# A change to a kernel

A Trainium2 kernel in Tile. Each change is traced through the code before it is run; then its result is given, and at the end why.

## The inputs

From the reference program:

~~~python
D_MODEL = 2048
BATCH = 1
SEQ = 256
DEPTH = 1
CHUNK = 64
NORM_EPS = 1e-6
GDN_HEADS = 8
GDN_HEAD_DIM = 128
GDN_WIDTH = GDN_HEADS * GDN_HEAD_DIM
GDN_CONV = 4
ATT_HEADS = 8
ATT_HEAD_DIM = 128
ATT_WIDTH = ATT_HEADS * ATT_HEAD_DIM
ATT_LEFT_CHUNKS = 8
BAND = (ATT_LEFT_CHUNKS + 1) * CHUNK
REL_MAX = 256
REL_SIZE = REL_MAX + CHUNK
D_FF = 5504
IN_SPLIT = (GDN_WIDTH, GDN_WIDTH, GDN_WIDTH, GDN_WIDTH, GDN_HEADS, GDN_HEADS,
            ATT_WIDTH, ATT_WIDTH, ATT_WIDTH, D_MODEL, D_MODEL)
IN_WIDTH = sum(IN_SPLIT)
kernel_name = "hybrid_gdn_chunkattn_macaron_block"
_drawn_inputs = setup_inputs
def setup_inputs(seed: int = 0) -> dict:
    key = jax.random.key(seed)
    ks = jax.random.split(key, 24)
    f32 = jnp.float32
    L = DEPTH
    nrm = lambda k, shape, fan_in: jax.random.normal(k, shape, f32) * (fan_in ** -0.5)
    gain = lambda k, shape: 1.0 + 0.02 * jax.random.normal(k, shape, f32)
    dt = jnp.exp(jax.random.uniform(ks[8], (L, GDN_HEADS), f32, math.log(1e-3), math.log(1e-1)))
    return {
        "x": jax.random.normal(ks[0], (BATCH, SEQ, D_MODEL), f32),
        "ffn1_norm": gain(ks[1], (L, D_MODEL)),
        "ffn1_w_gate": nrm(ks[2], (L, D_MODEL, D_FF), D_MODEL),
        "ffn1_w_up": nrm(ks[3], (L, D_MODEL, D_FF), D_MODEL),
        "ffn1_w_down": nrm(ks[4], (L, D_FF, D_MODEL), D_FF),
        "mix_norm": gain(ks[5], (L, D_MODEL)),
        "w_in": nrm(ks[6], (L, D_MODEL, IN_WIDTH), D_MODEL),
        "gdn_conv": nrm(ks[7], (L, GDN_CONV, 3 * GDN_WIDTH), GDN_CONV),
        "gdn_A_log": jnp.log(jax.random.uniform(ks[9], (L, GDN_HEADS), f32, 1.0, 16.0)),
        "gdn_dt_bias": dt + jnp.log(-jnp.expm1(-dt)),
        "gdn_out_norm": gain(ks[10], (L, GDN_HEAD_DIM)),
        "att_q_norm": gain(ks[11], (L, ATT_HEAD_DIM)),
        "att_k_norm": gain(ks[12], (L, ATT_HEAD_DIM)),
        "att_rel_bias": 0.1 * jax.random.normal(ks[13], (L, ATT_HEADS, REL_SIZE), f32),
        "w_branch_gdn": nrm(ks[14], (L, GDN_WIDTH, D_MODEL), GDN_WIDTH),
        "w_branch_att": nrm(ks[15], (L, ATT_WIDTH, D_MODEL), ATT_WIDTH),
        "w_out": nrm(ks[16], (L, D_MODEL, D_MODEL), D_MODEL),
        "ffn2_norm": gain(ks[17], (L, D_MODEL)),
        "ffn2_w_gate": nrm(ks[18], (L, D_MODEL, D_FF), D_MODEL),
        "ffn2_w_up": nrm(ks[19], (L, D_MODEL, D_FF), D_MODEL),
        "ffn2_w_down": nrm(ks[20], (L, D_FF, D_MODEL), D_FF),
    }
def setup_inputs(seed=0):
    import zlib
    import numpy as np
    out = dict(_drawn_inputs(seed))
    spreads = {}
    factors = {'ffn1_norm': 5.903,
     'mix_norm': 5.132,
     'gdn_out_norm': 8.0,
     'att_q_norm': 8.0,
     'att_k_norm': 8.0,
     'att_rel_bias': 29.238,
     'ffn2_norm': 22.304}
    for name, (base, spread) in spreads.items():
        noise = np.random.default_rng([zlib.crc32(name.encode()), seed]).standard_normal(out[name].shape)
        drawn = base * np.exp(spread * noise) if base else spread * noise
        out[name] = __import__('jax').numpy.asarray(drawn.astype(out[name].dtype))
    for name, factor in factors.items():
        out[name] = (out[name] * factor).astype(out[name].dtype)
    return out
~~~

## The kernel

This version passes the check below. Parts that the changes do not touch are left out, as marked.

~~~python
from collections import deque
from contextlib import ExitStack
from itertools import chain
import numpy as np
import concourse.bass as bass
import concourse.tile as tile
from concourse import mybir
from concourse._compat import with_exitstack
F32 = mybir.dt.float32
F32R = mybir.dt.float32r
AF = mybir.ActivationFunctionType
ALU = mybir.AluOpType
AX = mybir.AxisListType
P = 128
T = 256
D = 2048
KD = D // P
FF = 5504
KF = FF // P
H = 8
W = H * P
EPS = 1e-6
BIG = 1e30
NB = 22
NH = 2
FAST = (0, 2, 4)
FOUR = (0, 2, 4, 6)
DOWN = (2, 4, 6)
MIX = (0, 2, 4, 6)
SECOND = (1, 3, 0, 2, 4, 5, 6, 7)
DEEP = (2, 3, 5, 6)
LAST = {"1": (1, 3), "2": (1, 3, 4)}
TAIL = {"1": ((0, 1, 2, 3, 4, 5), (0, 1, 5, 3, 4, 2)), "2": ((0, 1, 2, 3, 4, 5), (0, 5, 1, 3, 4, 2))}
APART = (0, 1, 2, 4, 3, 7, 5, 6)
FIRST = (1, 0, 3, 2, 5, 4, 7, 6)
QUAD = {2: (0, 0), 3: (1, 0), 4: (0, 1), 8: (1, 1)}
BY_GROUP = {("1", 1): FAST[:2], ("1", 2): FOUR}
STAND = (3, 4, 6, 7)
GATE = (1, 3, 0, 2, 5, 4, 6, 7)
CHUNKS = ((0, 4), (4, 8), (8, 11))
B32 = 32
ZG = (352, 352, 336)
@with_exitstack
def block_kernel(ctx: ExitStack, tc: tile.TileContext, a: dict, out: bass.AP):
    nc = tc.nc
    PS = bass.MemoryType.PSUM
    cp = ctx.enter_context(tc.tile_pool(name="const", bufs=1))
    hp = ctx.enter_context(tc.tile_pool(name="heap", bufs=NB))
    tp = ctx.enter_context(tc.tile_pool(name="tmp", bufs=2))
    sp = ctx.enter_context(tc.tile_pool(name="small", bufs=1))
    dp = ctx.enter_context(tc.tile_pool(name="dram", bufs=1, space=bass.MemoryType.DRAM))
    accp = ctx.enter_context(tc.tile_pool(name="acc", bufs=4, space=PS))
    corep = ctx.enter_context(tc.tile_pool(name="core", bufs=4, space=PS))
    def heap(shape, dt, name):
        return hp.tile(shape, dt, tag="h", name=name)
    def half_tile(shape, dt, name):
        return hp.tile(shape, dt, tag="q", name=name, bufs=NH)
    def acc_bank(name):
        return accp.tile([P, 512], F32, tag="acc", name=name)
    def core_bank(name):
        return corep.tile([P, 512], F32, tag="core", name=name)
    def f32(ap):
        return ap.bitcast(F32)
    vec = cp.tile([P, a["vec"].shape[1]], F32, name="vec")
    nc.scalar.dma_start(vec, a["vec"])
    warm = cp.tile([P, 1], F32, name="warm")
    nc.vector.memset(warm, 0.0)
    nc.scalar.activation(warm, warm, AF.Square)
    xT = [heap([P, 8, T], F32, f"xT{b}") for b in range(2)]
    xd = [[dp.tile([P, 512], F32, name=f"xd{d}{t}") for t in range(2)] for d in range(4)]
    def load_x(k, n):
        nc.sync.dma_start(xT[k // 8][:, k % 8 : k % 8 + n, :], a["x"][:, k : k + n, :])
    zero = tp.tile([P, 512], mybir.dt.bfloat16, name="zero", tag="w", bufs=8)
    nc.vector.memset(zero, 0.0)
    idle_bank = core_bank("idle")
    for i in range(9):
        nc.tensor.matmul(idle_bank, zero[:, :P], zero, start=True, stop=True)
    cst = cp.tile([P, 6, P], F32, name="cst")
    ident, upper, lower, m_lo, m_up, ones = (cst[:, i, :] for i in range(6))
    hd = cp.tile([P, 2, H], F32, name="hd")
    vcol = lambda i: vec[:, i : i + 1]
    V_N = (0, KD, 2 * KD)
    V_CONV = 3 * KD
    V_QN, V_KN, V_ON = (V_CONV + 96 + i for i in range(3))
    def rsqrt(dst, v, n, nm):
        s = tp.tile([P, 32], F32, name=f"rs_s{nm}", tag="su", bufs=4)[:, :n]
        r = tp.tile([P, 32], F32, name=f"rs_r{nm}", tag="su", bufs=4)[:, :n]
        nc.scalar.activation(s, v, AF.Sqrt)
        nc.vector.reciprocal(r, s)
        nc.vector.tensor_mul(s, r, r)
        nc.vector.tensor_mul(s, s, v)
        nc.vector.tensor_scalar(s, s, -0.5, 1.5, op0=ALU.mult, op1=ALU.add)
        nc.vector.tensor_mul(dst, r, s)
    later = deque()
    def after(n, fn):
        later.append([n, fn])
    def tick():
        for job in later:
            job[0] -= 1
        while later and later[0][0] <= 0:
            later.popleft()[1]()
    def flush():
        while later:
            later.popleft()[1]()
    def split_to(hi, lo, src):
        nc.scalar.copy(hi, src)
        nc.vector.tensor_sub(lo, src, f32(hi))
    def turn(src, n, name):
        for c0 in range(0, n, 2):
            ps = core_bank(f"{name}_{c0}")
            m = min(2, n - c0)
            for c in range(m):
                for t in range(2):
                    nc.tensor.transpose(
                        ps[:, c * T + t * P : c * T + (t + 1) * P], src(t)[:, (c0 + c) * P : (c0 + c + 1) * P], ident
                    )
            yield c0, m, ps[:, : m * T].rearrange("p (c t) -> p c t", c=m)
    def act_sums(a, s):
        a0, a1, b0, b1 = a
        nc.vector.tensor_add(s[:, 0], a1, b1)
        nc.vector.tensor_sub(s[:, 1], s[:, 0], a0)
        nc.vector.tensor_sub(s[:, 2], a0, a1)
        nc.vector.tensor_sub(s[:, 3], b0, s[:, 1])
    class Xr:
        def __init__(self, nm, wi, fast=()):
            self.nm, self.wi, self.fast = nm, wi, fast
            self.blk, self.half = {}, None
            self.acc = sp.tile([P, 2, 4], F32, name=f"ssq{nm}", tag="ssq", bufs=2)
            self.rn = sp.tile([P, 2], F32, name=f"rn{nm}", tag="rn", bufs=2)
            self.half_rn = sp.tile([P, 2], F32, name=f"rh{nm}", tag="rh", bufs=2)
        def place(self, j):
            if j in self.fast:
                self.blk[j] = heap([P, 2, 8, P], F32R, f"xf{self.nm}_{j}")
            elif self.half is None:
                self.half = heap([P, 2, 2, 4, P], F32R, f"xr{self.nm}_{j}")
                self.blk[j] = self.half[:, 0]
            else:
                self.blk[j], self.half = self.half[:, 1], None
            return self.blk[j]
        def w(self, j, i):
            return vcol(V_N[self.wi] + 2 * j + i)
        def plain(self, j, src, later=None):
            for _ in self.plain_steps(j, src, later):
                pass
        def plain_steps(self, j, src, later=None):
            b = self.place(j)
            for i in range(2):
                hi, lo = (b[:, s, 2 * i : 2 * i + 2, :].rearrange("p t x -> p (t x)") for s in range(2))
                high = nc.scalar.activation(hi, src(i), AF.Copy, scale=self.w(j, i))
                low = lambda i=i, hi=hi, lo=lo: nc.vector.scalar_tensor_tensor(
                    lo, src(i), self.w(j, i), f32(hi), op0=ALU.mult, op1=ALU.subtract
                )
                later.append(low) if later is not None else low()
                yield high
        def scale(self, j, src, a):
            for i in range(2):
                nc.scalar.activation(
                    a[:, 2 * i : 2 * i + 2, :].rearrange("p t x -> p (t x)"), src(i), AF.Copy, scale=self.w(j, i)
                )
        def more(self, j, src, blocks=slice(4, 8)):
            a, s = (wide(f"x{x}{self.nm}{j}").rearrange("p (b x) -> p b x", x=P) for x in "as")
            self.scale(j, src, a)
            act_sums([a[:, b] for b in range(4)], s)
            for b, v in ((0, a), (4, s)):
                if b >= blocks.start:
                    split_to(self.blk[j][:, 0, b : b + 4], self.blk[j][:, 1, b : b + 4], v)
        def add(self, j, src):
            if j in self.fast:
                self.place(j)
                self.more(j, src, slice(0, 8))
            else:
                self.plain(j, src)
        def turn(self, g, xs):
            for c0, m, ps in turn(lambda t: xs[t], 4, f"xt{self.nm}{g}"):
                self.add(2 * g + c0 // 2, lambda i: ps[:, i, :])
        def square(self, g, xs, room=None):
            for t in range(2):
                sq = wide(f"sq{self.nm}_{g}{t}") if room is None else room[:, t]
                nc.scalar.activation(sq, xs[t], AF.Square, accum_out=self.acc[:, t, g : g + 1])
        def finish(self):
            v = sp.tile([P, 2], F32, name=f"nv{self.nm}", tag="nv", bufs=2)
            nc.vector.reduce_sum(v, self.acc, axis=AX.X)
            nc.vector.tensor_scalar(v, v, 1.0 / D, EPS, op0=ALU.mult, op1=ALU.add)
            rsqrt(self.rn, v, 2, f"n{self.nm}")
            if self.fast:
                nc.vector.tensor_scalar_mul(self.half_rn, self.rn, 0.5)
                nc.scalar.activation(warm, self.rn[:, 0:1], AF.Silu)
        def sums_of(self, j, i):
            return [self.blk[j][:, s, i] for s in range(2)]
        def more_again(self, pairs):
            sums = {}
            for i, j in enumerate(pairs):
                if i % 2 == 0:
                    tile = heap([P, 2, 2, 4, P], F32R, f"xm{self.nm}{j}_{taken[0]}")
                sums[j] = tile[:, i % 2]
            def make(j):
                a, s = (wide(f"m{x}{self.nm}{j}").rearrange("p (b x) -> p b x", x=P) for x in "as")
                nc.vector.tensor_add(a, f32(self.blk[j][:, 0]), f32(self.blk[j][:, 1]))
                act_sums([a[:, b] for b in range(4)], s)
                split_to(sums[j][:, 0], sums[j][:, 1], s)
            for i, j in enumerate(pairs):
                after(2 + 2 * i, lambda j=j: make(j))
            return lambda j, b: self.sums_of(j, b) if b < 4 else [sums[j][:, s, b - 4] for s in range(2)]
        def st(self, k, t):
            return self.sums_of(k // 2, 2 * (k % 2) + t)
    def quads(blk):
        return lambda k, t: [blk[k // 4][:, k % 4, s, t * P : (t + 1) * P] for s in range(2)]
    def t_pieces(src, c0, nt, k0, k1, order=None):
        for k in order or range(k0, k1, 2):
            e = min(k + 2, k1)
            yield src[c0 : c0 + nt, :, k * P : e * P].rearrange("c p x -> p c x"), nt, e - k
    def n_pieces(src, n, kt):
        per = 1024 // n
        for k in range(0, kt, per):
            e = min(k + per, kt)
            yield src[:, k * n : e * n], n, e - k
    FG = [(c, min(4, KF - c)) for c in range(0, KF, 4)]
    def fast_pairs(f, i):
        if f == "1" and i == 0:
            return ()
        if (f, i) in BY_GROUP:
            return BY_GROUP[f, i]
        return FOUR if i + (f == "1") and any(a0 <= i < a0 + 2 for a0, _ in CHUNKS) else FAST
    def pairs_of(f, i):
        return range(KD // 2) if i else FIRST if f == "1" else SECOND
    def down_pairs(f, a1):
        return DEEP if a1 < len(FG) else LAST[f]
    def down_order(f, a1, d):
        if a1 == len(FG):
            return TAIL[f][d // 2]
        return range(KD // 2) if d else APART
    def plan():
        for f in "12":
            for a0, a1 in CHUNKS:
                for i in range(a0, a1):
                    c, m = FG[i]
                    js = pairs_of(f, i)
                    gu = zip(*(t_pieces(a[w + f], c, m, 0, KD, [2 * j for j in js]) for w in ("wg", "wu")))
                    for j, p in zip(js, gu):
                        yield j in fast_pairs(f, i), p
                k0, k1 = FG[a0][0], sum(FG[a1 - 1])
                cols = lambda d, js=None: t_pieces(a["wd" + f], 4 * d, 4, k0, k1, js and [k0 + 2 * j for j in js])
                for d in (0, 2):
                    js = down_order(f, a1, d)
                    yield from sevens(cols(d, js), cols(d + 1, js), down_pairs(f, a1), js)
            if f == "2":
                return
            yield from mixing()
    def twos(pieces):
        for p in pieces:
            yield False, (p, next(pieces))
    def sevens(one, two, fast=DOWN, pairs=range(KD // 2)):
        for j, pieces in zip(pairs, zip(one, two)):
            yield j in fast, pieces
# ... lines 255 to 279 left out
    PREP, LOAD = 5, 2
    depth = [LOAD]
    def by_k(w, k):
        return w.rearrange("p (c k x) -> p c k x", k=2, x=P)[:, :, k, :]
    def load():
# ... lines 285 to 290 left out
        for at, (src, n, kk) in enumerate(pieces):
# ... lines 292 to 304 left out
        if i == 9:
            nc.sync.dma_start(cst[:, 1:], a["cst"][:, 1:])
        loaded.append((i, fast, pieces, raw))
    def begin():
        while len(loaded) < 1 + depth[0] and len(loaded) < left[0]:
            load()
        left[0] -= 1
        with ExitStack() as order:
            for ins in copied:
                order.enter_context(tc.issue_after(ins))
            if loaded[0][0] - 1 in range(1, 8):
                order.enter_context(tc.issue_after(casts[loaded[0][0] - 1].ins))
            split(*loaded.popleft())
            copied.clear()
    def split(i, fast, pieces, raw):
        if i in (2, 3, 5, 6, 7, 8):
            j = FIRST[i if i < 4 else i - 1]
            xr1.plain(j, pair_of_x(j), lows)
        if not fast:
            out = []
# ... lines 325 to 330 left out
            if i < 2:
                todo = [tuple(by_k(w[:, at], k) for w in (*hl, raw)) for at in range(2) for k in range(2)]
            x_first = xr1.plain_steps(FIRST[0], pair_of_x(FIRST[0])) if i == 0 else iter(())
            scaled = None
            for hi, lo, src in todo:
                with ExitStack() as order:
                    if scaled:
                        order.enter_context(tc.issue_after(scaled.ins))
                    casts[i] = nc.scalar.copy(hi, src)
                    if i == 0:
                        nc.vector.tensor_sub(lo, src, f32(hi))
# ... lines 342 to 344 left out
            for at, (src, n, kk) in enumerate(pieces):
# ... lines 346 to 349 left out
                else:
                    cols = [[w[:, at, j * n : (j + 1) * n] for j in range(kk)] for w in hl]
                out.append((1, (*cols, n), i))
            begun.append((todo, out))
            return
        tiled = len(pieces[0][0].shape) == 3
# ... lines 356 to 359 left out
        def by_row(w):
            if tiled:
                return w.rearrange("p b (c k x) -> p b k c x", k=2, x=P)
            return w.rearrange("p b (k n) -> p b k n", k=2)
        col = lambda w: w.rearrange("p (c x) -> p c x", x=P) if tiled else w
        R = by_row(raw[:, :, : 2 * n])
        S = s.rearrange("p b (c x) -> p b c x", x=P) if tiled else s
# ... lines 367 to 373 left out
        casts[i] = nc.scalar.copy(sh, s)
        parts.append((sh, sl, s))
        k = by_row(w1)
        w11, w21 = ([k[:, s, b] for s in range(2)] for b in range(2))
# ... lines 378 to 380 left out
        if i == 8:
            prods = [prods[at] for at in (0, 2, 3, 5, 1, 4, 6)]
        begun.append((parts, [(4, prods, i)]))
    begun, casts, subs, lows, copied = deque(), {}, {}, deque(), []
    taken = [0]
    def prepare():
        if not begun or (taken[0] and left[0]):
            begin()
        if len(begun) == 1 and taken[0] and left[0]:
            begin()
        todo, out = begun.popleft()
        for hi, lo, src in todo:
            last = subs[out[0][2]] = nc.vector.tensor_sub(lo, src, f32(hi))
        if lows:
            with tc.issue_after(last.ins):
                while lows:
                    lows.popleft()()
        ready.extend(out)
    left = [sum(1 for _ in plan())]
    def take_weights():
        tick()
        while sum(c for c, *_ in ready) <= min(PREP, taken[0]) and (left[0] or begun):
            prepare()
        taken[0] += 1
        _, piece, now[0] = ready.popleft()
        return piece
    now = [0]
    def behind_next():
        order = ExitStack()
        for found in (casts, subs):
            if now[0] + 1 in found:
                order.enter_context(tc.issue_after(found[now[0] + 1].ins))
        return order
    def run(gen):
        for _ in gen:
            pass
    def weave(core, fill):
        while True:
            with behind_next():
                n = next(core, None)
            if n is None:
                return
            for _ in range(n):
                next(fill, None)
    def product(dst, act, wt, start, stop):
        (ah, al), (wh, wl) = act, wt
        dst = dst[:, : int(np.prod(wh.shape[1:]))]
        if len(wh.shape) == 3:
            dst = dst.rearrange("p (c x) -> p c x", x=P)
        nc.tensor.matmul(dst, ah, wh, start=start, stop=False)
        nc.tensor.matmul(dst, ah, wl, start=False, stop=False)
        return nc.tensor.matmul(dst, al, wh, start=False, stop=stop)
    def gemm(pss, kt, st, n):
        run(gemm_steps(pss, kt, st, n))
    def gemm_steps(pss, kt, st, n):
        k = 0
        while k < kt:
            wh, wl, m = take_weights()
            assert m == n, (m, n)
            for w in zip(wh, wl):
                for t in range(2):
                    product(pss[t], st(k, t), w, k == 0, k == kt - 1)
                k += 1
            if k < kt:
                yield
    def pair(name):
        return [acc_bank(f"{name}{t}") for t in range(2)]
    def wide(name, n=512):
        return tp.tile([P, 512], F32, name=name, tag="w", bufs=8)[:, :n]
    def seven(nm, n, fast, act, jobs=(), feed=None, pairs=range(KD // 2), out=None, base=None, kt=KD, late=None, acc=(1, 2, 3, 4)):
# ... lines 451 to 456 left out
        def add(b, act, wt):
            if b not in banks:
                banks[b] = (acc_bank if b in (QUAD if late else acc) else core_bank)(f"p{nm}_{b}")[:, :n]
            done[b] += 1
            last = product(banks[b], act, wt, done[b] == 1, done[b] == size[b])
            if out and b in out and done[b] == size[b]:
                e = wide(f"e{nm}_{b}", n)
                nc.scalar.copy(e, banks[b])
                spare[b] = e
            return last
        ev, spare = {}, {}
        idle, last = 0, None
        for at_pair, j in enumerate(pairs):
# ... lines 470 to 475 left out
            else:
                for s in range(2):
                    wh, wl, _ = take_weights()
                    if feed and s == 0:
                        with ExitStack() as order:
                            if last:
                                order.enter_context(tc.issue_after(last.ins))
                            feed(at_pair)
                    final = late if at_pair == len(pairs) - 1 else None
                    kw = list(enumerate(zip(wh, wl)))
                    if not final:
                        for k, w in kw:
                            with ExitStack() as order:
                                if feed and at_pair < 2 and last:
                                    order.enter_context(tc.issue_after(last.ins))
                                for t in range(2):
                                    last = add((2, 4, 3, 8)[2 * s + t], act(j, 2 * k + t), w)
                        if nm == "wo2" and s == 0 and at_pair == len(pairs) - 1:
                            for b in (2, 4):
                                nc.vector.tensor_add(ev[b], banks[b], ev[b])
# ... lines 496 to 502 left out
                    else:
                        for t, b in enumerate((3, 8)):
                            final[1 + t](ev)
                            if b == 8 and len(final) > 3:
                                cols = lambda w, x: [h[:, 2 * x : 2 * x + 2] for h in w]
                                for k, w in kw:
                                    product(banks[b][:, :T], act(j, 2 * k + t), cols(w, 0), False, k == 1)
                                nc.vector.tensor_add(ev[b], banks[b], ev[b])
                                final[3](0, 0, 4, ev)
                                rest = core_bank("rest")[:, :T]
                                for k, w in kw:
                                    product(rest, act(j, 2 * k + t), cols(w, 1), k == 0, k == 1)
# ... lines 515 to 521 left out
                    idle += 1
                    if idle > 3 and jobs and j > max(fast, default=-1):
                        jobs.popleft()()
                    while at_pair == KD // 2 - 1 and s == 1 and jobs:
                        jobs.popleft()()
            if fast and j == fast[-1]:
                idle = 1
                g0, u0, g1, u1 = (wide(f"e{nm}_{x}", n) for x in range(4))
                nc.scalar.copy(g0, banks[1])
                nc.vector.tensor_add(u0, banks[6], g0)
                nc.vector.tensor_add(g1, banks[7], u0)
                nc.vector.tensor_add(u1, banks[5], g1)
                nc.vector.tensor_add(u0, banks[5], u0)
                ev = {2: g0, 3: u0, 4: g1, 8: u1}
                if base:
                    for b, x in base.items():
                        nc.vector.tensor_add(ev[b], x, ev[b])
        if out:
            for b, put in out.items():
                put(ev[b])
                put(spare[b])
            return None
        if not fast:
            return banks
        for b in () if late else (3, 8) if nm == "wo2" else (2, 3, 4, 8):
            nc.vector.tensor_add(ev[b], banks[b], ev[b])
        return ev
    def gate_up(nm, f, i, xr, jobs, feed):
        c, m = FG[i]
        n, fast = m * P, fast_pairs(f, i)
        acc = (1, 2, 3, 8) if f == "2" and i == 0 else (1, 2, 3, 4)
        src = seven(f"f{nm}_{c}", n, fast, xr.sums_of, jobs, feed, pairs_of(f, i), acc=acc)
        if not fast:
            banks = src
            src = {b: wide(f"e{nm}_{c}_{b}", n) for b in QUAD}
            for b in QUAD:
                (nc.scalar.copy if b % 4 else nc.vector.tensor_copy)(src[b], banks[b])
            feed(8)
        gs = [src[b] for b in (2, 4)]
        us = [src[b] for b in (3, 8)]
        def gated():
            for t in range(2):
                nc.scalar.activation(gs[t], src[(2, 4)[t]], AF.Silu, scale=xr.rn[:, t : t + 1])
            for t in range(2):
                nc.vector.scalar_tensor_tensor(
                    us[t], src[(3, 8)[t]], xr.half_rn[:, t : t + 1], gs[t], op0=ALU.mult, op1=ALU.mult
                )
        if fast:
            gated()
        else:
            after(4, gated)
        return us
    def bank_sums(ps, more, nm):
        s = wide(f"s{nm}").rearrange("p (b x) -> p b x", x=P)
        b = ps.rearrange("p c (t x) -> p (c t) x", x=P)
        nc.scalar.copy(s[:, 2], b[:, 1])
        act_sums([b[:, 0], s[:, 2], b[:, 2], b[:, 3]], s)
        split_to(more[:, 0], more[:, 1], s)
    def residual(d, nm):
        xs = heap([P, 4, 512], F32, f"res{nm}_{d}")
        base = {}
        for i, (b, (dd, t)) in enumerate(QUAD.items()):
            nc.sync.dma_start(xs[:, i], xd[d + dd][t])
            base[b] = xs[:, i]
        return base
    def by_group(ev):
        return [[ev[b] for b, (g, _) in QUAD.items() if g == dd] for dd in range(2)]
    def ffn(nm, xr, nxt, feed):
        f = "1" if nxt else "2"
        jobs = deque()
        def hidden(hb, us, m, c0, more):
            for c, mm, ps in turn(lambda t: us[t][:, c0 * P :], min(2, m - c0), f"{hb.name}_{c0}"):
                dst = hb[:, c0 : c0 + mm]
                split_to(dst[:, :, 0, :], dst[:, :, 1, :], ps)
                if more is not None:
                    bank_sums(ps, more, f"{hb.name}_{c0}")
        for a0, a1 in CHUNKS:
            hid, fast, sums, half = [], down_pairs(f, a1), {}, None
            for i in range(a0, a1):
                m = FG[i][1]
                us = gate_up(nm, f, i, xr, jobs, feed if i == 0 else None)
                hb = heap([P, 4, 2, T], F32R, f"hid{nm}_{i}")
                hid.append(hb)
                for c0 in range(0, m, 2):
                    j = 2 * (i - a0) + c0 // 2
                    if j in fast:
                        half = heap([P, 2, 2, 4, P], F32R, f"hs{nm}_{i}{j}") if half is None else half
                        sums[j], half = (half[:, 0], half) if len(sums) % 2 == 0 else (half[:, 1], None)
                    jobs.append(lambda hb=hb, us=us, m=m, c0=c0, s=sums.get(j): hidden(hb, us, m, c0, s))
            n = 3
            while jobs:
                after(n, jobs.popleft())
                n += 1
            last = a1 == len(FG)
            act = quads(hid)
            block = lambda j, b: act(2 * j + b // 2, b % 2) if b < 4 else [sums[j][:, s, b - 4] for s in range(2)]
            kt = sum(FG[a1 - 1]) - FG[a0][0]
            for d in (0,) if last else (0, 2):
                out = {
                    b: lambda e, dst=xd[d + dd][t]: nc.gpsimd.dma_start(dst, e, accum_op=ALU.add)
                    for b, (dd, t) in QUAD.items()
                }
                seven(f"d{nm}_{a0}{d}", 512, fast, block, pairs=down_order(f, a1, d), out=out, kt=kt)
            if not last:
                continue
            xs, done = {}, nxt.turn if nxt else store
            def again():
                xs.update(enumerate(by_group(residual(0, f"d{nm}"))))
                for d in range(2):
                    nxt and nxt.square(d, xs[d], heap([P, 2, 512], F32, f"sq{nm}{d}"))
            def near(ev):
                if nxt:
                    xs[2] = [ev[b] for b in (2, 4)]
                    put(xs[2], 2)
                    nxt.square(2, xs[2])
                    after(3, lambda: done(2, xs[2]))
                else:
                    done(2, [ev[b] for b in (2, 4)])
            after(6, again)
            late = [lambda ev: done(0, xs[0]), lambda ev: done(1, xs[1]), near]
            if not nxt:
                late.append(lambda t, n, m, ev: ends(t, n, m, ev[(3, 8)[t]]))
            base = residual(2, f"d{nm}")
            ev = seven(f"d{nm}_{a0}2", 512, fast, block, pairs=down_order(f, a1, 2), base=base, kt=kt, late=late)
            if nxt:
                norm(nxt, 3, [ev[b] for b in (3, 8)])
    def put(xs, d):
        for t in range(2):
            nc.sync.dma_start(xd[d][t], xs[t])
    def norm(nxt, d, xs):
        put(xs, d)
        nxt.square(d, xs)
        after(3, lambda: nxt.turn(d, xs))
    last_room = []
    def ends(t, n, m, xs):
        if not last_room:
            last_room.append(heap([P, 4, T], F32, "y3"))
        ps = core_bank(f"yt3{t}{n}")[:, : m * P]
        for c in range(m):
            nc.tensor.transpose(ps[:, c * P : (c + 1) * P], xs[:, (n + c) * P : (n + c + 1) * P], ident)
        y = last_room[0][:, n : n + m, t * P : (t + 1) * P]
        (nc.vector.tensor_copy if n else nc.scalar.copy)(y, ps.rearrange("p (c x) -> p c x", c=m))
        nc.sync.dma_start(out[:, 12 + n : 12 + n + m, t * P : (t + 1) * P], y)
    def store(d, xs):
        room = heap([P, 4, T], F32, f"y{d}")
        for c0, m, ps in turn(lambda t: xs[t], 4, f"yt{d}"):
            y = room[:, c0 : c0 + m]
            if c0:
                nc.vector.tensor_copy(y, ps)
            else:
                nc.scalar.copy(y, ps)
            nc.sync.dma_start(out[:, 4 * d + c0 : 4 * d + c0 + m, :], y)
    def attention_project(xr, ab):
# ... lines 675 to 677 left out
        for g, n in enumerate(ZG):
            pss = pair(f"pav{g}")
            gemm(pss, KD, xr.st, n)
            if g == 0:
                xr.finish()
            if g == 1:
                act = xr.more_again(MIX)
# ... lines 685 to 701 left out
    def attention(nat, ob):
# ... lines 703 to 705 left out
        ss = sp.tile([P, 2, 2, H], F32, name="att_ss")
# ... lines 707 to 713 left out
        v = sp.tile([P, 2, 2, H], F32, name="att_v")
        nc.vector.tensor_scalar(v, ss, 1.0 / P, EPS, op0=ALU.mult, op1=ALU.add)
        r = sp.tile([P, 2, 2, H], F32, name="att_r")
# ... lines 717 to 719 left out
        qk = sp.tile([P, 1], F32, name="att_qk")
# ... lines 721 to 723 left out
        for i, nm in enumerate("qk"):
# ... lines 725 to 730 left out
            for t in range(2):
                for g in range(2):
                    ps = core_bank(f"atr{nm}{t}{g}")
                    for j in range(4):
                        nc.tensor.transpose(ps[:, j * P : (j + 1) * P], nat[nm][:, t, 4 * g + j, :], ident)
# ... lines 736 to 739 left out
                    else:
                        nc.scalar.copy(dst, src)
                    yield 1
        qT, kT, vn = tr["q"], tr["k"], nat["v"]
# ... lines 744 to 746 left out
        def scores(i, t, h0):
            hn, nk = 4 // (t + 1), (t + 1) * P
            psv = core_bank(f"as{i}").rearrange("p (h k) -> p h k", h=hn)
            for j in range(hn):
                nc.tensor.matmul(
# ... lines 752 to 757 left out
            mx = sp.tile([P, hn], F32, name=f"mx{i}", tag="mx", bufs=3)
            nc.vector.tensor_reduce(mx, s, axis=AX.X, op=ALU.max, negate=True)
            den = sp.tile([P, hn], F32, name=f"den{i}", tag="den", bufs=3)
# ... lines 761 to 763 left out
        def turn(i, t, h0):
            hn, den = 4 // (t + 1), dens[i]
            s = scr[:, i % 2].rearrange("p (h k) -> p h k", h=hn)
            nc.vector.reciprocal(den, den)
            for j in range(hn):
                nc.vector.tensor_scalar_mul(s[:, j, :], s[:, j, :], den[:, j : j + 1])
            pt = core_bank(f"apt{i}")
            for j in range(4):
                nc.tensor.transpose(pt[:, j * P : (j + 1) * P], scr[:, i % 2, j * P : (j + 1) * P], ident)
            nc.scalar.copy(scr[:, 2 + i % 2], pt)
        def values(i, t, h0):
            hn = 4 // (t + 1)
            pT = scr[:, 2 + i % 2].rearrange("p (h a k) -> p h a k", h=hn, k=P)
            po = core_bank(f"ao{i}")
            for j in range(hn):
                for b in range(t + 1):
                    nc.tensor.matmul(
                        po[:, j * P : (j + 1) * P], vn[:, b, h0 + j, :], pT[:, j, b, :], start=(b == 0), stop=(b == t)
                    )
            dst = ob[h0 // 4][:, h0 % 4 : h0 % 4 + hn, :, t * P : (t + 1) * P]
            split_to(dst[:, :, 0, :], dst[:, :, 1, :], po[:, 0 : hn * P].rearrange("p (h k) -> p h k", h=hn))
# ... lines 785 to 823 left out
    def small(nm):
        return sp.tile([P, 2, H], F32, name=f"gs_{nm}")
    def gdn_decay(ab, dec):
# ... lines 827 to 843 left out
        al = sp.tile([P, H], F32, name="gs_al")
# ... lines 845 to 856 left out
        G = small("G")
        nc.vector.tensor_copy(G.rearrange("p t h -> p (t h)"), pG[:, 0 : 2 * H])
        eL = sp.tile([P, H], F32, name="gs_eL")
# ... lines 860 to 865 left out
        GT = sp.tile([16, P], F32, name="gdn_GT")
        nc.vector.tensor_copy(GT, pT[0:16, 0:P])
        gd = dp.tile([16, P], F32, name="gdn_G")
        nc.sync.dma_start(gd, GT)
        dec.update(beta=beta, G=G, eG=eG, eL=eL, gd=gd)
    def gdn_core(blk, dec, res):
        QT, KT, VT = blk["q"], blk["k"], blk["v"]
# ... lines 873 to 876 left out
        ss = sp.tile([P, 2, 2, H], F32, name="gdn_ss")
# ... lines 878 to 927 left out
        for t in range(2):
            for hh in range(2):
                ps = core_bank(f"pkk{t}{hh}")
                for j in range(4):
                    h = 4 * hh + j
# ... lines 933 to 940 left out
        A = units(E1)
        Dp = dg.rearrange("p (j a u) -> p j a u", a=2, u=2 * H)
        L = lw.rearrange("p (j i) -> p j i", i=B32)
        for n, b in enumerate(strips):
# ... lines 945 to 947 left out
            else:
                nc.scalar.copy(Dp[b], src)
        yield 3
        nc.vector.transpose(lw, dg)
        tiles = (slice(0, H), slice(H, 2 * H))
        pk = {}
        def packed(n):
            pk[n] = heap([P, 2, H, P], F32, f"gdn_pk{n}")
            nc.gpsimd.memset(pk[n], 0.0)
            for lo, hi in halves(n):
                nc.gpsimd.tensor_copy(pk[n][hi, 0, :, lo], A[hi, tiles[0], lo])
                nc.gpsimd.tensor_copy(pk[n][lo, 0, :, hi], A[hi, tiles[1], lo])
        for j in range(B32 - 1):
            if j == 20:
# ... lines 962 to 970 left out
        Tt = heap([P, 2 * H, P], F32, "gdn_T")
        nc.gpsimd.memset(Tt, 0.0)
        packed(64)
        nc.vector.transpose(ls[:, 1], ls[:, 0])
        yield 2
        def block(b, us):
            return ls[b, 1].rearrange("p (c a u) -> p u a c", a=2, u=2 * H)[:, us]
        R = ls[:, 2].rearrange("p (u c) -> p u c", c=64)
        Q = ls[:, 3].rearrange("p (u c) -> p u c", c=64)
        for lo, hi in halves(32):
            nc.vector.transpose(R[hi, :, 0:32], block(hi, tiles[0]))
            nc.vector.transpose(R[lo, :, 0:32], block(hi, tiles[1]))
            for at, us in ((lo, tiles[0]), (hi, tiles[1])):
                nc.scalar.copy(pk[32][at, 1, :, at].rearrange("p u (a c) -> p u a c", a=2), block(lo, us))
        for b in strips:
            nc.vector.transpose(Tt[b, :, b], block(b, slice(0, 2 * H)))
        for b in (0, 32):
            for o, us in zip((0, 64), tiles):
                at = slice(b + o, b + o + 32)
                nc.scalar.copy(pk[64][at, 1, :, at].rearrange("p u (a c) -> p u a c", a=2), block(slice(b, b + 32), us))
        yield 2
        for n in (32, 64):
            if n == 64:
                for o, us in zip((0, 64), tiles):
                    nc.vector.transpose(pk[64][o + 32 : o + 64, 1, :, o : o + 32], Tt[0:32, us, 32:64])
                for lo, hi in halves(64):
                    nc.vector.tensor_copy(R[hi], Tt[hi, tiles[0], hi])
                    nc.scalar.copy(R[lo], Tt[hi, tiles[1], hi])
                yield 1
            for st, rhs in enumerate((R, Q)):
                ps = core_bank(f"pd{n}{st}").rearrange("p (u c) -> p u c", c=64)
                for u in range(H):
                    nc.tensor.matmul(ps[:, u, :n], pk[n][:, st, u], rhs[:, u, :n], start=True, stop=True)
                if st == 0:
                    nc.scalar.copy(Q[:, :, :n], ps[:, :, :n])
                else:
                    for lo, hi in halves(n):
                        nc.vector.tensor_copy(Tt[lo, tiles[0], hi], ps[lo, :, :n])
                        nc.scalar.copy(Tt[lo, tiles[1], hi], ps[hi, :, :n])
                yield 2
        for t in range(2):
            for hh in range(2):
                hs = slice(4 * hh, 4 * hh + 4)
                ps = core_bank(f"pqk{t}{hh}")
                for j in range(4):
                    h = 4 * hh + j
                    nc.tensor.matmul(ps[:, j * P : (j + 1) * P], tk(KT, h, t), tk(QT, h, t), start=True, stop=True)
                nc.vector.tensor_mul(E2[:, t, hs], grp(ps), E2[:, t, hs])
                pv = core_bank(f"pvt{t}{hh}")
                for j in range(4):
                    nc.tensor.transpose(pv[:, j * P : (j + 1) * P], tk(VT, 4 * hh + j, t), ident)
# ... lines 1022 to 1025 left out
        S = QT[:, :, 0:P]
        o = E2
        for t in range(2):
            for hh in range(2):
                hs = slice(4 * hh, 4 * hh + 4)
                if t == 1:
                    p1 = core_bank(f"pks{hh}")
                    for j in range(4):
                        h = 4 * hh + j
# ... lines 1035 to 1041 left out
                    yield 1
                p2 = core_bank(f"py{t}{hh}")
                for j in range(4):
                    h = 4 * hh + j
                    nc.tensor.matmul(p2[:, j * P : (j + 1) * P], Tt[:, H * t + h], tk(VT, h, t), start=True, stop=True)
                nc.scalar.copy(VT[:, hs, t * P : (t + 1) * P], grp(p2))
                yield 1
                if t == 0:
                    p3 = core_bank(f"psS{hh}")
                    for j in range(4):
                        h = 4 * hh + j
                        nc.tensor.matmul(p3[:, j * P : (j + 1) * P], kd[:, h], tk(VT, h, 0), start=True, stop=True)
                    nc.scalar.copy(S[:, hs], grp(p3))
                p4 = core_bank(f"po{t}{hh}")
                for j in range(4):
                    h = 4 * hh + j
# ... lines 1058 to 1060 left out
                else:
                    p5 = core_bank(f"pqs{hh}")
                    for j in range(4):
                        h = 4 * hh + j
# ... lines 1065 to 1076 left out
            nc.scalar.activation(sq, o[:, t], AF.Square)
            nc.vector.reduce_sum(so[:, t], sq, axis=AX.X)
        nc.vector.scalar_tensor_tensor(so, so, 1.0 / P, qe, op0=ALU.mult, op1=ALU.add)
        ro = small("ro")
        rsqrt(ro.rearrange("p t h -> p (t h)"), so.rearrange("p t h -> p (t h)"), 16, "go")
        res[:] = o, ro
    def z_project(xr, res, acts):
        z = heap([P, 2, H, P], F32, "gdn_z")
        for g in range(2):
            if g:
                acts.append(xr.more_again(MIX))
            pss = pair(f"pz{g}")
            yield from gemm_steps(pss, KD, xr.st, 512)
            for t in range(2):
                nc.scalar.activation(
                    z[:, t, 4 * g : 4 * g + 4, :], pss[t].rearrange("p (h d) -> p h d", h=4),
                    AF.Silu, scale=xr.rn[:, t : t + 1],
                )
            yield
        res.append(z)
    def gdn_out(o, ro, z, oa):
        for t in range(2):
            for hh in range(2):
                for j in range(4):
                    h = 4 * hh + j
                    nc.vector.scalar_tensor_tensor(
                        o[:, t, h], o[:, t, h], ro[:, t, h : h + 1], z[:, t, h], op0=ALU.mult, op1=ALU.mult
                    )
                ps = core_bank(f"pot{t}{hh}")
                for j in range(4):
                    nc.tensor.transpose(ps[:, j * P : (j + 1) * P], o[:, t, 4 * hh + j], ident)
                src = ps.rearrange("p (h k) -> p h k", h=4)
                dst = oa[hh][:, :, :, t * P : (t + 1) * P]
                nc.scalar.activation(dst[:, :, 0, :], src, AF.Copy, scale=vcol(V_ON))
                nc.vector.scalar_tensor_tensor(
                    dst[:, :, 1, :], src, vcol(V_ON), f32(dst[:, :, 0, :]), op0=ALU.mult, op1=ALU.subtract
                )
                yield 1
    xr1 = Xr("1", 0, FOUR)
    def stand(k4):
        xs = [wide(f"xs{k4}{t}") for t in range(2)]
        for t in range(2):
            ps = (acc_bank if t and k4 % 2 else core_bank)(f"xs{k4}{t}")
            for j in range(4):
                k = 4 * k4 + j
                nc.tensor.transpose(ps[:, j * P : (j + 1) * P], xT[k // 8][:, k % 8, t * P : (t + 1) * P], ident)
            copied.append((nc.vector.tensor_copy if t and k4 % 2 else nc.scalar.copy)(xs[t], ps).ins)
        xr1.square(k4, xs)
        put(xs, k4)
    pair_of_x = lambda j: lambda i: xT[j // 4][:, (2 * j) % 8 + i, :]
    load()
    load()
    def more(s):
        xr1.more(FIRST[s], pair_of_x(FIRST[s]))
    def feed(s):
        if s == 0:
            with tc.issue_after(casts[0].ins):
                xr1.plain(FIRST[1], pair_of_x(FIRST[1]))
        if s == 8:
            nc.sync.dma_start(hd, a["hd"].partition_broadcast(P))
            after(2, lambda: more(7))
            after(4, xr1.finish)
            return
        if s > 1 and FIRST[s - 1] in xr1.fast:
            with tc.issue_after(casts[s + 1].ins):
                more(s - 1)
        for k4 in range(4):
            if s == STAND[k4]:
                stand(k4)
    xr2 = Xr("2", 1)
    ffn("1", xr1, xr2, feed)
    ob = [heap([P, 4, 2, T], F32R, f"ob{i}") for i in range(2)]
    ab = sp.tile([P, 2, 2, H], F32, name="gdn_ab")
    nat, act = attention_project(xr2, ab)
    blk = {}
    fill = gdn_project(xr2, blk, act)
    next(fill)
    dec = {}
    weave(chain(gdn_decay(ab, dec), attention(nat, ob)), fill)
    run(fill)
    flush()
    G1, G0 = [], []
    def branch_att():
        depth[0] = LOAD - 1
        G1.extend(heap([P, D], F32, f"gate1{t}") for t in range(2))
        for d in range(4):
            pss = pair(f"pwb{d}")
            yield from gemm_steps(pss, H, quads(ob), 512)
            with behind_next():
                for t in range(2):
                    nc.scalar.copy(G1[t][:, 512 * d : 512 * (d + 1)], pss[t])
            yield
        depth[0] = LOAD
    def gate_att(ds):
        for d in ds:
            pss = pair(f"pg1{d}")
            yield from gemm_steps(pss, KD, xr2.st, 512)
            for t in range(2):
                cs = slice(512 * d, 512 * (d + 1))
                s = wide(f"gt{d}{t}")
                nc.scalar.activation(s, pss[t], AF.Sigmoid, scale=xr2.rn[:, t : t + 1])
                nc.vector.tensor_mul(G1[t][:, cs], G1[t][:, cs], s)
            yield
    def gate_gdn(act):
        G0.extend(heap([P, D], F32, f"gate0{t}") for t in range(2))
        for d in (0, 2):
            ev = seven(f"g0{d}", 512, MIX, act, pairs=GATE)
            for b, (dd, t) in QUAD.items():
                nc.scalar.activation(
                    G0[t][:, 512 * (d + dd) : 512 * (d + dd + 1)], ev[b], AF.Sigmoid, scale=xr2.rn[:, t : t + 1]
                )
# ... lines 1188 to 1195 left out
    def merged(d):
        mg.append(heap([P, 4, 2, T], F32R, f"mg{d}"))
        for c0, m, ps in turn(lambda t: G1[t][:, 512 * d : 512 * (d + 1)], 4, f"mt{d}"):
            dst = mg[d][:, c0 : c0 + m]
            split_to(dst[:, :, 0, :], dst[:, :, 1, :], ps)
            j = 2 * d + c0 // 2
            if j in DOWN:
                bank_sums(ps, ms[j], f"mg{j}")
    mh = [heap([P, 2, 2, 4, P], F32R, f"ms{i}") for i in range(2)]
    ms = {j: mh[i // 2][:, i % 2] for i, j in enumerate(DOWN)}
    for d in range(4):
        pss = pair(f"pwa{d}")
        gemm(pss, H, quads(oa), 512)
        for t in range(2):
# ... lines 1210 to 1212 left out
            nc.vector.tensor_add(G1[t][:, cs], G1[t][:, cs], s)
        after(2, lambda d=d: merged(d))
    xr3 = Xr("3", 2, FOUR)
    mq = quads(mg)
    block = lambda j, b: mq(2 * j + b // 2, b % 2) if b < 4 else [ms[j][:, s, b - 4] for s in range(2)]
    for d in (0, 2):
        ev = seven(f"wo{d}", 512, DOWN, block, base=residual(d, "wo"))
        for dd, xs in enumerate(by_group(ev)):
            norm(xr3, d + dd, xs)
    ffn("3", xr3, None, lambda s: s == 5 and xr3.finish())
_ORDER = ["x", "vec", "cst", "xid", "hd", "bias", "wg1", "wu1", "wd1", "wa", "wv", "wc", "wgt", "wbr", "wo", "wg2", "wu2", "wd2"]
def _tiles_t(w):
    k, c = w.shape
    return np.ascontiguousarray(
        w.reshape(k // P, P, c // P, P).transpose(2, 1, 0, 3).reshape(c // P, P, k)
    )
def _tiles_n(w, n):
    k, c = w.shape
    return np.ascontiguousarray(
        w.reshape(k // P, P, c // n, n).transpose(2, 1, 0, 3).reshape(c // n, P, (k // P) * n)
    )
# ... lines 1234 to 1277 left out
def kernel(**inputs):
# ... lines 1279 to 1283 left out
    for name in _ORDER:
        args[name] = nc.dram_tensor(name, m[name].shape, mybir.dt.from_np(m[name].dtype), kind="ExternalInput").ap()
    out = nc.dram_tensor("y", (P, KD, T), F32, kind="ExternalOutput").ap()
# ... lines 1287 to 1292 left out
~~~

## The check

Each version is built for the chip and then run in the instruction-level simulator with its race detector on. The run must end, and the outputs must be finite and agree with the reference within bounds. A version can fail by a data race, a semaphore race, a deadlock, NaN or inf, wrong values, a read of memory that it has not written, or a refusal by the build. The simulator fills memory that was never written with NaN and refuses most reads of bytes that still belong to an earlier tile. Tile gives a tile its slot at its first write; tiles of one tag take their slots in the order in which the code first writes them, while other ready work may be reordered; a deadlock over slots is found when the kernel is built.

## Change 1, to the kernel above

~~~diff
--- before.py
+++ after.py
@@ -35,7 +35,7 @@
 FIRST = (1, 0, 3, 2, 5, 4, 7, 6)
 QUAD = {2: (0, 0), 3: (1, 0), 4: (0, 1), 8: (1, 1)}
 BY_GROUP = {("1", 1): FAST[:2], ("1", 2): FOUR}
-STAND = (3, 4, 6, 7)
+STAND = (3, 4)
 GATE = (1, 3, 0, 2, 5, 4, 6, 7)
 CHUNKS = ((0, 4), (4, 8), (8, 11))
 B32 = 32
@@ -569,7 +569,7 @@
         if fast:
             gated()
         else:
-            after(4, gated)
+            after(12, gated)
         return us
     def bank_sums(ps, more, nm):
         s = wide(f"s{nm}").rearrange("p (b x) -> p b x", x=P)
@@ -1116,11 +1116,13 @@
     def stand(k4):
         xs = [wide(f"xs{k4}{t}") for t in range(2)]
         for t in range(2):
-            ps = (acc_bank if t and k4 % 2 else core_bank)(f"xs{k4}{t}")
+            ps = (acc_bank if t and k4 == 1 else core_bank)(f"xs{k4}{t}")
             for j in range(4):
                 k = 4 * k4 + j
                 nc.tensor.transpose(ps[:, j * P : (j + 1) * P], xT[k // 8][:, k % 8, t * P : (t + 1) * P], ident)
-            copied.append((nc.vector.tensor_copy if t and k4 % 2 else nc.scalar.copy)(xs[t], ps).ins)
+            ins = (nc.vector.tensor_copy if t and k4 % 2 else nc.scalar.copy)(xs[t], ps).ins
+            if k4 < 2:
+                copied.append(ins)
         xr1.square(k4, xs)
         put(xs, k4)
     pair_of_x = lambda j: lambda i: xT[j // 4][:, (2 * j) % 8 + i, :]
@@ -1134,13 +1136,13 @@
                 xr1.plain(FIRST[1], pair_of_x(FIRST[1]))
         if s == 8:
             nc.sync.dma_start(hd, a["hd"].partition_broadcast(P))
-            after(2, lambda: more(7))
-            after(4, xr1.finish)
+            for n, job in ((2, lambda: more(7)), (8, lambda: stand(2)), (10, lambda: stand(3)), (11, xr1.finish)):
+                after(n, job)
             return
         if s > 1 and FIRST[s - 1] in xr1.fast:
             with tc.issue_after(casts[s + 1].ins):
                 more(s - 1)
-        for k4 in range(4):
+        for k4 in range(2):
             if s == STAND[k4]:
                 stand(k4)
     xr2 = Xr("2", 1)
~~~

### Trace

1. The diff, in order.
 - `STAND` shrinks to `(3, 4)`, so only two entries remain in it.
 - The non-fast branch of `gate_up` queues `gated` with `after(12, gated)` instead of 4. This touches the four `wide` tiles of group 0 (tag "w", `bufs=8`).
 - `stand`: the second bank comes from `acc` only for `k4 == 1`, so `stand(3)` takes two "core" banks. Only `k4 < 2` appends to `copied`.
 - `feed(8)`: the queue becomes `more(7)` at 2, `stand(2)` at 8, `stand(3)` at 10 and `finish` at 11. Each stand uses "w" tiles, banks, `acc` columns and `xd`.
 - The `feed` loop runs over `range(2)`, matching the shorter `STAND`.

2. `STAND` and the loop. `for k4 in range(2): if s == STAND[k4]` indexes 0 and 1 of a two-element tuple, so it stays in range. `stand(0)` runs at s=3 and `stand(1)` at s=4. Groups 2 and 3 come only from the queue. Each of the four groups is called exactly once, so every column of `acc` is written by `square(k4, xs)`.

3. `copied` and banks. `copied` feeds `issue_after` in `begin()`, which only adds ordering edges. Leaving out groups 2 and 3 removes no data dependency, since Tile tracks those. For `stand(3)`, `core_bank` replaces `acc_bank`: same shape, same PSUM, read by ScalarE and VectorE, which is legal. At its tick, banks 5, 6, 7 of group 1 have been evacuated by the adds after `fast[-1]`, and bank 8 still holds a core slot (`acc=(1, 2, 3, 4)`). Three core slots can be free for two banks. This place closes.

4. When do the queued jobs run? `take_weights` calls `tick()` first, which decrements every job and pops from the front. Group 0 of ffn "1" has `fast == ()`, so after `seven` returns, `feed(8)` queues its four jobs and then `after(12, gated)` follows. The deque is `more(7)`=2, `stand(2)`=8, `stand(3)`=10, `finish`=11, `gated`=12. The counts ascend, so the front never blocks a due job. `finish` precedes `gated`, so `xr.rn` and `half_rn` are written before `gated` is traced.

5. Group 1 by hand. `fast_pairs("1", 1)` gives `BY_GROUP` entry `FAST[:2]`, i.e. (0, 2), and the pairs are `range(8)`. A fast pair's prepared entry is a single `(4, prods, i)`; the line that takes it is left out, but one entry is one take. A plain pair takes two. The ticks are:
 - j=0: tick 1
 - j=1: ticks 2, 3 (`more(7)` at 2)
 - j=2: tick 4
 - j=3: ticks 5, 6
 - j=4: ticks 7, 8 (`stand(2)` at 8)
 - j=5: ticks 9, 10 (`stand(3)` at 10)
 - j=6: ticks 11, 12 (`finish`, `gated`)

6. Does `hidden` of group 0 still follow its `gated`? The jobs for c0=0 and c0=2 are appended when `gate_up` returns. In group 1, `if fast and j == fast[-1]: idle = 1` runs after j=2. Then idle is 2 and 3 over j=3 and 4 at j=4, s=0, where `if idle > 3 and jobs and j > max(fast, default=-1)` pops a job. That is tick 7; the second pops at tick 8. `gated` is traced at tick 12. So `hidden` transposes `us` while it still holds the bare up-projection copied from the banks, without SiLU or `half_rn`. Previously `gated` ran at tick 4, ahead of both. This is a wrong-value fault on every schedule, provided the kernel builds at all.

7. Does the "w" tag have room? The tag has eight slots. At the end of group 0, `src = {b: wide(...) for b in QUAD}` writes four tiles. Tiles 2 and 4 are used by the `AF.Silu` activation of `gated` and read again by its `scalar_tensor_tensor`; tiles 3 and 8 are written by that same instruction. None of the four can be released before `gated`, which reads `xr.rn`. The early `hidden` does not end the life of tiles 3 and 8, since `gated` still writes them later in the code.

8. The other four. At tick 2, `more(7)` takes two slots for `a` and `s`; neither depends on `rn`, so they come back. After j=2 (tick 4) the line `g0, u0, g1, u1 = (wide(f"e{nm}_{x}", n) for x in range(4))` gives four more tiles, written from `banks[1]`, `[6]`, `[7]`, `[5]`. They become `ev` of group 1. At the end of `seven` they take `nc.vector.tensor_add(ev[b], banks[b], ev[b])`, and group 1's own `gated()` then reads them with `scale=xr.rn[...]`. All four also live until `rn` exists.

9. Slot count at tick 8: four of group 0 plus four of group 1 make 8 of 8 held. `stand(2)` now asks for `wide("xs20")` and `wide("xs21")`, with first write `(…nc.scalar.copy)(xs[t], ps)`. These are the ninth and tenth tiles. Can an earlier tile supply the slot? The tiles of `stand(0)`, `stand(1)`, their squares, `zero` and `more` do give slots back, but those slots are already needed by the eight above. Any use of "w" in the left-out lines could only raise the demand.

10. Can another order break the jam? First writes within a tag go in code order, so `xs20` comes after `g0..u1` and cannot move ahead of them. Freeing any of the eight needs `rn`. `rn` comes from `finish`, whose `nc.vector.reduce_sum(v, self.acc, axis=AX.X)` reads all four columns of `acc`. Column 2 is written by `square(2, xs)` with `accum_out=self.acc[:, t, g : g + 1]`, which reads `xs` of `stand(2)`. So `xs20` waits for a slot, the slot waits for a `gated`, `gated` waits for `rn`, `rn` waits for column 2, and column 2 waits for `xs20`. The cycle is closed.

11. Does it depend on the unseen fast branch's tick count? With two takes per fast pair, j=2 would end at tick 6, still before tick 8, so `g0..u1` still come first. One prepared entry per fast pair makes one the natural count. The result holds in both cases.

12. Before the change, `finish` and `gated` both ran at tick 4, ahead of the evacuation after j=2, and all the stands ran inside group 0 before `src` was written. Group 0's gate tiles could therefore be released without waiting on a later "w" tile. The move of `stand(2)` behind both sets of four tiles creates the jam.

13. Ranking. Two faults stand: the early `hidden` (step 6), which would give finite but wrong values, and the slot cycle (steps 7 to 10). The cycle is met first because slots are settled when the kernel is built, and it needs no particular timing. The forecast is a deadlock over the eight "w" slots, reported by the build before any value is computed.

Verdict before the run: it deadlocks (chance of passing: 3 in 100).

### Result

The version deadlocked.

~~~text
DeadlockException: Deadlock detected!
Tile xs20_690 (needed by I-697, InstTensorCopy from kernel.py::1123) is waiting for a slot of tag 'w' of pool 'tmp' (bufs=8); all of that tag's slots are held by e1_0_2_545, e1_0_3_546, e1_0_4_547, e1_0_8_548, ef1_4_0_655, ef1_4_1_656, ef1_4_2_657, ef1_4_3_658.
Tile hid1_0_554_2_0_795 (needed by I-796, InstMatmult from kernel.py::114) is waiting for a slot of tag 'core' of pool 'core' (bufs=4); all of that tag's slots are held by xs20_692, xs21_698, xs30_750, xs31_756.
Tile s22_1047 (needed by I-1050, InstTensorTensor from kernel.py::367) is waiting for a slot of tag 'h' of pool 'heap' (bufs=22); all of that tag's slots are held by hid1_0_554, raw21_953, raw22_974, raw23_1023, raw24_1044, sh16_779, sh18_899, sh20_985, sl16_780, sl18_900, sl20_986, wh17_834, wh19_956, wh21_1026, wl17_835, wl19_957, xf1_0_143, xf1_2_206, xf1_4_288, xf1_6_410, xr1_1_132, xr1_5_254.
If the tiles on a line above must be live at the same time, raise bufs= for their tag or give some of them another tag.
  line 1289, in kernel: with tile.TileContext(nc) as tc:
~~~

## Trying a fix

Steps 6 to 10 found both faults. The message gives the cycle: xs20 lacks one of eight "w" slots, held by e1_0_2, e1_0_3, e1_0_4, e1_0_8 and ef1_4_0 to ef1_4_3. The repair needs stands, finish and gated before that evacuation and before hidden.

~~~diff
--- before.py
+++ after.py
@@ -570,5 +570,5 @@
             gated()
         else:
-            after(12, gated)
+            after(4, gated)
         return us
     def bank_sums(ps, more, nm):
@@ -1137,5 +1137,5 @@
         if s == 8:
             nc.sync.dma_start(hd, a["hd"].partition_broadcast(P))
-            for n, job in ((2, lambda: more(7)), (8, lambda: stand(2)), (10, lambda: stand(3)), (11, xr1.finish)):
+            for n, job in ((1, lambda: stand(2)), (2, lambda: more(7)), (2, lambda: stand(3)), (4, xr1.finish)):
                 after(n, job)
             return
~~~

Four "w" tiles of group 0 leave four slots, enough for two xs and two squares of each stand. finish and gated run at tick 4, before the four evacuation tiles and the first hidden at tick 7. The risk is "core": at tick 2 banks 5, 6 and 7 likely hold three slots, so the two banks of stand(3) take turns in the fourth before bank 8 needs it. xT[1] lives slightly longer in the heap. Both look bearable. Chance of passing: 88 in 100.

The patched version passed the check.

The run confirms that stands 2 and 3 fit behind group 0 when `finish` and `gated` stay at 4; it was not run on a chip. The patch cures the fault and gives up only the longer delays of 8, 10, 11 and 12. The forecast's "the first hidden at tick 7" likely is false: the message's numbers point to tick 9, which leaves `gated` first all the same. The "core" count leaned on left-out lines.

## Why change 1 failed

The deciding rule, from the check's description, is that tiles of one tag are first written in code order. Before the change every stand ran inside group 0, ahead of the four tiles that wait for `gated`, so `finish` waited for no "w" tile written after them. The `core` and `h` lines are likely consequences.

The second fault, of step 6, follows another rule: Tile takes dependencies from the order of the code, so a `hidden` traced before `gated` reads the bare projection. `after(4, gated)` ends that too.

On a chip. The build stops while the instructions are being ordered, so no program exists and nothing reaches a chip.

The trace in hindsight. The forecast was right. Step 10 decided it, on the slots counted in steps 7 to 9.

Step 6 is false in "the second pops at tick 8". The message numbers `hid1_0_554_2_0_795`, the bank of the second `hidden`, after `xs31_756` of `stand(3)`, so that job ran at tick 10 or later. So step 5's "ticks 7, 8" for j=4 is false too, as are its "ticks 9, 10" for j=5 and "ticks 11, 12" for j=6, which come after that job, and "That is tick 7" in step 6 and "(tick 4)" in step 8 likely fall with it. One entry is one take, as `ready.popleft()` shows, but one tick per fast pair was assumed over left-out lines. Two ticks per fast pair would likely put the two jobs at ticks 9 and 10, matching those numbers, and step 11 had covered that count.

Both jobs would still precede `gated` at 12, so the second fault of step 6 likely stood (not run). The patched version does not have it: `after(4, gated)` is back.

To carry over. When a change delays producers of a statistic in a kernel with a fixed-slot tag, list the tiles of that tag that wait for the statistic, and check in code order that the delayed producer does not itself need another tile of the tag once they fill it.
